# Start-up phase reordered: the relative-bias table and the transpose of the small parameter rows are issued earlier, around the input normalisation loop

A Trainium2 kernel in Tile, reviewed for correctness before it was run.

## The reference

~~~python
import math
import jax, jax.numpy as jnp
from jax import lax
import numpy as np
D_MODEL = 1024
BATCH = 1
SEQ = 512
DEPTH = 1
HEAD_DIM = 64
DIFF_HEADS = 4
DIFF_V_DIM = 2 * HEAD_DIM
DSA_HEADS = 4
DSA_LATENT = 128
DSA_V_DIM = 64
IDX_HEADS = 8
IDX_DIM = 32
DSA_TOPK_MAX = 256
MOBA_HEADS = 4
MOBA_BLOCK = 256
MOBA_TOPK_MAX = 3
N_BUCKETS = 32
MAX_DISTANCE = 128
N_BIAS_HEADS = DIFF_HEADS + DSA_HEADS + MOBA_HEADS
D_FF = 4 * D_MODEL
Q_BLOCK = 128
MOBA_Q_CHUNK = 32
EPS = 1e-6
A_Q = DIFF_HEADS * 2 * HEAD_DIM
A_K = DIFF_HEADS * 2 * HEAD_DIM
A_V = DIFF_HEADS * DIFF_V_DIM
B_Q = DSA_HEADS * DSA_LATENT
B_KV = DSA_LATENT
B_IQ = IDX_HEADS * IDX_DIM
B_IK = IDX_DIM
B_IW = IDX_HEADS
C_QKV = MOBA_HEADS * HEAD_DIM
G_COLS = 3 * D_MODEL
SPLIT_SIZES = (A_Q, A_K, A_V, B_Q, B_KV, B_IQ, B_IK, B_IW, C_QKV, C_QKV, C_QKV, G_COLS)
IN_COLS = A_Q + A_K + A_V + B_Q + B_KV + B_IQ + B_IK + B_IW + 3 * C_QKV + G_COLS
kernel_name = 'hybrid_gated_diff_dsa_moba_block'
def rmsnorm(x, g):
    xf = x.astype(jnp.float32)
    y = xf * lax.rsqrt(jnp.mean(xf * xf, axis=-1, keepdims=True) + EPS)
    return y.astype(x.dtype) * g
def split_cols(p):
    out = []
    off = 0
    for n in SPLIT_SIZES:
        out.append(p[..., off:off + n])
        off += n
    return out
def t5_bucket(dist):
    max_exact = N_BUCKETS // 2
    n = jnp.maximum(dist, 0)
    nf = jnp.maximum(n, 1).astype(jnp.float32)
    large = max_exact + (jnp.log(nf / max_exact) / math.log(MAX_DISTANCE / max_exact)
                         * (N_BUCKETS - max_exact)).astype(jnp.int32)
    large = jnp.minimum(large, N_BUCKETS - 1)
    return jnp.where(n < max_exact, n, large)
def diff_attention(q, k, v, lam, lam_init, subln_g, bias_a):
    B, S, H = q.shape[0], q.shape[1], q.shape[2]
    E = v.shape[-1]
    kpos = jnp.arange(S)
    scale = HEAD_DIM ** -0.5
    bias_t = bias_a.T
    def block(i):
        q0 = i * Q_BLOCK
        qb = lax.dynamic_slice_in_dim(q, q0, Q_BLOCK, axis=1)
        qpos = q0 + jnp.arange(Q_BLOCK)
        dist = qpos[:, None] - kpos[None, :]
        bias = bias_t[:, t5_bucket(dist)]
        logits = jnp.einsum('bqhmd,bkhmd->bhmqk', qb, k).astype(jnp.float32) * scale + bias[None, :, None]
        logits = jnp.where(dist >= 0, logits, -jnp.inf)
        p = jax.nn.softmax(logits, axis=-1)
        attn = p[:, :, 0] - lam * p[:, :, 1]
        return jnp.einsum('bhqk,bkhe->bqhe', attn.astype(v.dtype), v)
    o = lax.map(block, jnp.arange(S // Q_BLOCK))
    o = jnp.moveaxis(o, 0, 1).reshape(B, S, H, E)
    o = rmsnorm(o, subln_g) * (1.0 - lam_init)
    return o.reshape(B, S, H * E)
def dsa_attention(q_lat, kv_lat, iq, ik, iw, w_uv, bias_b):
    B, S, H, R = q_lat.shape
    topk = min(DSA_TOPK_MAX, S // 4)
    kpos = jnp.arange(S)
    bidx = jnp.arange(B)[:, None, None]
    hidx = jnp.arange(H)[None, None, :, None]
    bias_t = bias_b.T
    idx_scale = (IDX_HEADS ** -0.5) * (IDX_DIM ** -0.5)
    def block(i):
        q0 = i * Q_BLOCK
        qpos = q0 + jnp.arange(Q_BLOCK)
        qb = lax.dynamic_slice_in_dim(q_lat, q0, Q_BLOCK, axis=1)
        iqb = lax.dynamic_slice_in_dim(iq, q0, Q_BLOCK, axis=1)
        iwb = lax.dynamic_slice_in_dim(iw, q0, Q_BLOCK, axis=1)
        causal = qpos[:, None] >= kpos[None, :]
        s_idx = jax.nn.relu(jnp.einsum('bqhd,bkd->bqhk', iqb, ik))
        score = jnp.einsum('bqhk,bqh->bqk', s_idx, iwb).astype(jnp.float32) * idx_scale
        score = jnp.where(causal[None], score, -jnp.inf)
        _, sel = lax.top_k(score, topk)
        dist = qpos[None, :, None] - sel
        valid = dist >= 0
        kv_sel = kv_lat[bidx, sel]
        logits = jnp.einsum('bqhr,bqkr->bqhk', qb, kv_sel).astype(jnp.float32) * (R ** -0.5)
        bias = bias_t[hidx, t5_bucket(dist)[:, :, None, :]]
        logits = jnp.where(valid[:, :, None, :], logits + bias, -jnp.inf)
        p = jax.nn.softmax(logits, axis=-1)
        return jnp.einsum('bqhk,bqkr->bqhr', p.astype(kv_sel.dtype), kv_sel)
    o = lax.map(block, jnp.arange(S // Q_BLOCK))
    o = jnp.moveaxis(o, 0, 1).reshape(B, S, H, R)
    o = jnp.einsum('bshr,hre->bshe', o, w_uv)
    return o.reshape(B, S, H * DSA_V_DIM)
def moba_attention(q, k, v, bias_c):
    B, S, H, Dh = q.shape
    nb = -(-S // MOBA_BLOCK)
    sp = nb * MOBA_BLOCK
    pad = ((0, 0), (0, sp - S), (0, 0), (0, 0))
    k_bh = jnp.pad(k, pad).reshape(B, nb, MOBA_BLOCK, H, Dh).transpose(0, 3, 1, 2, 4)
    v_bh = jnp.pad(v, pad).reshape(B, nb, MOBA_BLOCK, H, Dh).transpose(0, 3, 1, 2, 4)
    k_mean = jnp.mean(k_bh, axis=3)
    topb = min(MOBA_TOPK_MAX, nb)
    bias_t = bias_c.T
    bi = jnp.arange(B)[:, None, None, None]
    hi = jnp.arange(H)[None, :, None, None]
    hi5 = jnp.arange(H)[None, :, None, None, None]
    blk_ids = jnp.arange(nb)
    in_blk = jnp.arange(MOBA_BLOCK)
    scale = Dh ** -0.5
    def chunk(i):
        q0 = i * MOBA_Q_CHUNK
        qpos = q0 + jnp.arange(MOBA_Q_CHUNK)
        j = q0 // MOBA_BLOCK
        qc = lax.dynamic_slice_in_dim(q, q0, MOBA_Q_CHUNK, axis=1).transpose(0, 2, 1, 3)
        gate = jnp.einsum('bhqd,bhnd->bhqn', qc, k_mean).astype(jnp.float32)
        gate = jnp.where(blk_ids < j, gate, -jnp.inf)
        _, sel = lax.top_k(gate, topb)
        sel_valid = sel < j
        k_sel = k_bh[bi, hi, sel]
        v_sel = v_bh[bi, hi, sel]
        lp = jnp.einsum('bhqd,bhqnkd->bhqnk', qc, k_sel).astype(jnp.float32) * scale
        dist_p = qpos[None, None, :, None, None] - (sel[..., None] * MOBA_BLOCK + in_blk)
        lp = lp + bias_t[hi5, t5_bucket(dist_p)]
        lp = jnp.where(sel_valid[..., None], lp, -jnp.inf).reshape(B, H, MOBA_Q_CHUNK, topb * MOBA_BLOCK)
        k_own = lax.dynamic_slice_in_dim(k_bh, j, 1, axis=2)[:, :, 0]
        v_own = lax.dynamic_slice_in_dim(v_bh, j, 1, axis=2)[:, :, 0]
        lo = jnp.einsum('bhqd,bhkd->bhqk', qc, k_own).astype(jnp.float32) * scale
        dist_o = qpos[:, None] - (j * MOBA_BLOCK + in_blk)[None, :]
        lo = jnp.where(dist_o >= 0, lo + bias_t[:, t5_bucket(dist_o)][None], -jnp.inf)
        p = jax.nn.softmax(jnp.concatenate([lp, lo], axis=-1), axis=-1)
        pp = p[..., :topb * MOBA_BLOCK].reshape(B, H, MOBA_Q_CHUNK, topb, MOBA_BLOCK)
        po = p[..., topb * MOBA_BLOCK:]
        o = (jnp.einsum('bhqnk,bhqnkd->bhqd', pp.astype(v.dtype), v_sel)
             + jnp.einsum('bhqk,bhkd->bhqd', po.astype(v.dtype), v_own))
        return o.transpose(0, 2, 1, 3)
    o = lax.map(chunk, jnp.arange(S // MOBA_Q_CHUNK))
    return jnp.moveaxis(o, 0, 1).reshape(B, S, H * Dh)
def setup_inputs(seed: int = 0) -> dict:
    key = jax.random.key(seed)
    ks = jax.random.split(key, 20)
    def nrm(k, shape, s):
        return jax.random.normal(k, shape, jnp.float32) * s
    return {
        'x': nrm(ks[0], (BATCH, SEQ, D_MODEL), 1.0),
        'c': nrm(ks[1], (BATCH, D_MODEL), 1.0),
        'rel_bias': nrm(ks[2], (N_BUCKETS, N_BIAS_HEADS), 0.5),
        'ada_w': nrm(ks[3], (DEPTH, D_MODEL, 6 * D_MODEL), D_MODEL ** -0.5),
        'ada_b': nrm(ks[4], (DEPTH, 6 * D_MODEL), 0.02),
        'norm_mix': 1.0 + nrm(ks[5], (DEPTH, D_MODEL), 0.02),
        'w_in': nrm(ks[6], (DEPTH, D_MODEL, IN_COLS), D_MODEL ** -0.5),
        'gate_b': nrm(ks[7], (DEPTH, G_COLS), 0.02),
        'diff_lambda': nrm(ks[8], (DEPTH, 4, HEAD_DIM), 0.1),
        'diff_subln': 1.0 + nrm(ks[9], (DEPTH, DIFF_V_DIM), 0.02),
        'dsa_kv_norm': 1.0 + nrm(ks[10], (DEPTH, DSA_LATENT), 0.02),
        'dsa_w_uv': nrm(ks[11], (DEPTH, DSA_HEADS, DSA_LATENT, DSA_V_DIM), DSA_LATENT ** -0.5),
        'w_br_a': nrm(ks[12], (DEPTH, A_V, D_MODEL), A_V ** -0.5),
        'w_br_b': nrm(ks[13], (DEPTH, DSA_HEADS * DSA_V_DIM, D_MODEL), (DSA_HEADS * DSA_V_DIM) ** -0.5),
        'w_br_c': nrm(ks[14], (DEPTH, C_QKV, D_MODEL), C_QKV ** -0.5),
        'w_o': nrm(ks[15], (DEPTH, D_MODEL, D_MODEL), D_MODEL ** -0.5),
        'norm_mlp': 1.0 + nrm(ks[16], (DEPTH, D_MODEL), 0.02),
        'w_ff1': nrm(ks[17], (DEPTH, D_MODEL, D_FF), D_MODEL ** -0.5),
        'w_ff2': nrm(ks[18], (DEPTH, D_FF, D_MODEL), D_FF ** -0.5),
        'norm_final': 1.0 + nrm(ks[19], (D_MODEL,), 0.02),
    }
def reference(x, c, rel_bias, ada_w, ada_b, norm_mix, w_in, gate_b, diff_lambda, diff_subln,
              dsa_kv_norm, dsa_w_uv, w_br_a, w_br_b, w_br_c, w_o, norm_mlp, w_ff1, w_ff2,
              norm_final):
    B, S, _ = x.shape
    bias_tab = rel_bias.astype(jnp.float32)
    bias_a = bias_tab[:, :DIFF_HEADS]
    bias_b = bias_tab[:, DIFF_HEADS:DIFF_HEADS + DSA_HEADS]
    bias_c = bias_tab[:, DIFF_HEADS + DSA_HEADS:]
    cond = jax.nn.silu(c)
    for l in range(DEPTH):
        mod = (cond @ ada_w[l] + ada_b[l]).reshape(B, 6, D_MODEL)[:, :, None, :]
        shift1, scale1, gate1 = mod[:, 0], mod[:, 1], mod[:, 2]
        shift2, scale2, gate2 = mod[:, 3], mod[:, 4], mod[:, 5]
        u = rmsnorm(x, norm_mix[l]) * (1.0 + scale1) + shift1
        aq, ak, av, bq, bkv, biq, bik, biw, cq, ck, cv, g = split_cols(u @ w_in[l])
        lam_init = 0.8 - 0.6 * math.exp(-0.3 * l)
        dl = diff_lambda[l].astype(jnp.float32)
        lam = jnp.exp(jnp.sum(dl[0] * dl[1])) - jnp.exp(jnp.sum(dl[2] * dl[3])) + lam_init
        y_a = diff_attention(aq.reshape(B, S, DIFF_HEADS, 2, HEAD_DIM),
                             ak.reshape(B, S, DIFF_HEADS, 2, HEAD_DIM),
                             av.reshape(B, S, DIFF_HEADS, DIFF_V_DIM),
                             lam, lam_init, diff_subln[l], bias_a) @ w_br_a[l]
        y_b = dsa_attention(bq.reshape(B, S, DSA_HEADS, DSA_LATENT),
                            rmsnorm(bkv, dsa_kv_norm[l]),
                            biq.reshape(B, S, IDX_HEADS, IDX_DIM), bik, biw,
                            dsa_w_uv[l], bias_b) @ w_br_b[l]
        y_c = moba_attention(cq.reshape(B, S, MOBA_HEADS, HEAD_DIM),
                             ck.reshape(B, S, MOBA_HEADS, HEAD_DIM),
                             cv.reshape(B, S, MOBA_HEADS, HEAD_DIM), bias_c) @ w_br_c[l]
        gates = jax.nn.sigmoid(g + gate_b[l]).reshape(B, S, 3, D_MODEL)
        merged = gates[:, :, 0] * y_a + gates[:, :, 1] * y_b + gates[:, :, 2] * y_c
        x = x + gate1 * (merged @ w_o[l])
        u2 = rmsnorm(x, norm_mlp[l]) * (1.0 + scale2) + shift2
        h = jnp.square(jax.nn.relu(u2 @ w_ff1[l]))
        x = x + gate2 * (h @ w_ff2[l])
    return rmsnorm(x, norm_final)
_drawn_inputs = setup_inputs
def setup_inputs(seed=0):
    import zlib
    import numpy as np
    out = dict(_drawn_inputs(seed))
    spreads = {}
    factors = {'norm_mix': 5.567,
     'gate_b': 8.0,
     'diff_lambda': 2.851,
     'diff_subln': 34.745,
     'dsa_kv_norm': 8.0,
     'norm_mlp': 11.762,
     'norm_final': 23.559}
    for name, (base, spread) in spreads.items():
        noise = np.random.default_rng([zlib.crc32(name.encode()), seed]).standard_normal(out[name].shape)
        drawn = base * np.exp(spread * noise) if base else spread * noise
        out[name] = __import__('jax').numpy.asarray(drawn.astype(out[name].dtype))
    for name, factor in factors.items():
        out[name] = (out[name] * factor).astype(out[name].dtype)
    return out
~~~

## The kernel before

This version passed the check below.

Parts that the change does not touch are left out, as marked.

~~~python
import math
from collections import deque
from contextlib import ExitStack
from itertools import chain, islice
import numpy as np
import concourse.bass as bass
import concourse.tile as tile
from concourse import mybir
from concourse.masks import make_identity
from concourse._compat import with_exitstack
F32 = mybir.dt.float32
F32R = mybir.dt.float32r
AF = mybir.ActivationFunctionType
ALU = mybir.AluOpType
AX = mybir.AxisListType
PSUM = bass.MemoryType.PSUM
S = 512
D = 1024
NT = 4
KT = 8
NEG = -1.0e30
TAKEN = -3.0e38
EPS = 1e-6
N_BUCKETS = 32
MAX_DISTANCE = 128
# ... lines 26 to 101 left out
def block_kernel(ctx: ExitStack, tc: tile.TileContext, x, c, rel_bias, ada_w, ada_b, norm_mix, w_in,
# ... lines 103 to 109 left out
    const = ctx.enter_context(tc.tile_pool(name="const", bufs=1))
    small = ctx.enter_context(tc.tile_pool(name="small", bufs=8))
    wp = ctx.enter_context(tc.tile_pool(name="wp", bufs=2))
    big = ctx.enter_context(tc.tile_pool(name="big", bufs=4))
    ps = ctx.enter_context(tc.tile_pool(name="ps", bufs=1, space=PSUM))
    dram = ctx.enter_context(tc.tile_pool(name="dram", bufs=1, space=bass.MemoryType.DRAM))
    ctx.enter_context(tc.manual_schedule())
    flow = Flow()
    NEVER = 1 << 30
    banks = {"mm": 2, "S": 3, "T": 1, "O": 2}
    def bank(tag, name):
        return ps.tile([128, 512], F32, tag=tag, name=name, bufs=banks[tag])
    def big_tile(name, dt=F32, shape=(128, 8, 512)):
        return big.tile(list(shape), dt, tag="big", name=name)
    def s1(name, w=1):
        return small.tile([128, w], F32, tag=f"s{w}", name=name)
# ... lines 126 to 157 left out
    NG = 8
    PRODUCTS = (1, 5, 7, 6, 2, 3, 4)
# ... lines 160 to 165 left out
    for q in range(2):
        for g in (NG - 2, NG - 1):
            add_f2(g, q)
    order = list(chunks)
    raws, parts = {}, {}
    def fetch(i, pieces=1):
        if i >= len(order) or order[i] in raws or chunks[order[i]][0] is None:
            return
        src, a, b = chunks[order[i]]
        raw = wp.tile([128, a, b], F32, tag="raw", name=f"raw_{order[i]}")
        for p in range(pieces):
            sl = slice(p * a // pieces, (p + 1) * a // pieces)
            nc.sync.dma_start(raw[:, sl], src[:, sl])
        raws[order[i]] = raw
    def split_hi(i, p, pieces=2, pool=None):
        if i >= len(order):
            return
        n = order[i]
        _, a, b = chunks[n]
        if p == 0 and pool:
            both = pool.tile([128, 5120], F32R, tag="acc", name=f"hl_{n}")
            parts[n] = tuple(both[:, j * a * b:(j + 1) * a * b].rearrange("p (a b) -> p a b", a=a) for j in range(2))
        elif p == 0:
            parts[n] = (wp.tile([128, a, b], F32R, tag="hi", name=f"hi_{n}"),
                        wp.tile([128, a, b], F32R, tag="lo", name=f"lo_{n}"))
        sl = slice(p * a // pieces, (p + 1) * a // pieces)
        nc.scalar.activation(parts[n][0][:, sl], raws[n][:, sl], AF.Copy)
    def split_lo(i, p, pieces=2, eng=None):
        if i >= len(order):
            return
        n = order[i]
        a = chunks[n][1]
        sl = slice(p * a // pieces, (p + 1) * a // pieces)
        if eng is None and n in ("bra1", "wo00"):
            eng = (nc.vector, nc.gpsimd)[p]
        if eng is None:
            eng = nc.gpsimd if n[0] in "cg" and n not in ("c0", "ga0", "ga1") or n in ("a2", "a1", "a3", "brb") else nc.vector
        eng.tensor_tensor(parts[n][1][:, sl], raws[n][:, sl], parts[n][0][:, sl].bitcast(F32),
                          op=ALU.subtract)
    def use(name, when=(2, 5, 7, 12)):
        i = order.index(name)
        fetch(i + 2)
        if i + 1 < len(order) and order[i + 1] not in parts:
            flow.at(when[0], lambda: split_hi(i + 1, 0))
            flow.at(when[1], lambda: split_hi(i + 1, 1))
            flow.at(when[2], lambda: split_lo(i + 1, 0))
            flow.at(when[3], lambda: split_lo(i + 1, 1))
        return parts[name]
    crow = const.tile([8, 128], F32, name="crow")
    nc.sync.dma_start(crow, c.rearrange("o (r p) -> (o r) p", p=128))
    ident = const.tile([128, 128], F32, name="ident")
    make_identity(nc, ident)
    eps = const.tile([128, 1], F32, name="eps")
    nc.vector.memset(eps, EPS)
    ones = const.tile([128, 1], F32, name="ones")
    nc.vector.memset(ones, 1.0)
    dl = const.tile([128, 2, 2, 64], F32, name="dl")
    rb = const.tile([33, 12], F32, name="rb")
    nc.vector.memset(rb, 0.0)
    nc.vector.memset(rb[32:33, :], 1.0)
    nc.gpsimd.dma_start(rb[0:32, :], rel_bias)
    C_NM, C_AB, C_GB, C_SUB, C_KVN, C_ALL = 0, 8, 56, 80, 81, 82
    vrow = const.tile([C_ALL, 128], F32, name="vrow")
    small_rows = [(C_NM, norm_mix, 8), (C_AB, ada_b, 48), (C_GB, gate_b, 24), (C_SUB, diff_subln, 1),
                  (C_KVN, dsa_kv_norm, 1)]
    start = ExitStack()
    st = start.enter_context(tc.tile_pool(name="st", bufs=1))
    oh = st.tile([33, 640], F32, name="oh")
    nc.gpsimd.dma_start(oh, onehot)
    xt = big_tile("xt", shape=(128, 4, 1024))
    for t in range(NT):
        nc.sync.dma_start(xt[:, t], x[t * 128:(t + 1) * 128])
    for r0, src, n in small_rows:
        nc.gpsimd.dma_start(vrow[r0:r0 + n], src.rearrange("o (r p) -> (o r) p", p=128))
    QS = order[:3]
    SHARES = ((0, 2), (2, 4), (4, 6), (6, 8))
    ada = {}
    for n in QS:
        pool, tag = (st, "") if n == "b1" else (wp, "raw")
        raws[n] = pool.tile([128, 8, 256], F32, tag=tag or "raw1", name=f"raw_{n}")
    def fetch_share(q):
        k0, k1 = SHARES[q]
        n, c0 = (k1 - k0) * 128, k0 * 128
        ada[q] = st.tile([128, 8, 2, 256], F32, tag="ada", name=f"ada{q}", bufs=2)[:, :, :, 0:n]
        if n == 128:
            for g in range(2):
                for sl in range(2):
                    nc.sync.dma_start(ada[q][:, 4 * g:4 * g + 4, sl, :], rows(ada_w, g * 512, 4, sl * 1024 + c0, n))
        else:
            for k in range(KT):
                nc.sync.dma_start(ada[q][:, k], ada_w[k * 128:(k + 1) * 128, 0:2048].rearrange(
                    "p (s c) -> p s c", s=2)[:, :, c0:c0 + n])
        for name in QS:
            nc.sync.dma_start(raws[name][:, k0:k1], chunks[name][0][:, k0:k1])
    for q in range(2):
        fetch_share(q)
    vcol = const.tile([128, C_ALL], F32, name="vcol")
    cond = const.tile([128, 8], F32, name="cond")
    le = const.tile([128, 2], F32, name="le")
    nlam = const.tile([128, 1], F32, name="nlam")
    lam_init = 0.8 - 0.6 * math.exp(-0.0)
    xnT = big_tile("xnT")
    junk = st.tile([128, 1024], F32, name="junk")
    xss = [s1(f"ss{t}") for t in range(NT)]
    xtp = {}
    def x_square(t):
        nc.scalar.activation(junk, xt[:, t], AF.Square, accum_out=xss[t])
    def x_norm(t):
        nc.scalar.activation(xss[t], xss[t], AF.Sqrt, bias=eps, scale=1.0 / D)
        nc.vector.reciprocal(xss[t], xss[t])
        nc.vector.tensor_scalar(xt[:, t], xt[:, t], xss[t], None, op0=ALU.mult)
    def x_turn(t):
        for g in range(2):
            tp = xtp[t, g] = bank(("S", "O")[g], f"xtp{t}{g}")
            for k in range(4):
                nc.tensor.transpose(tp[:, k * 128:(k + 1) * 128],
                                    xt[:, t, (4 * g + k) * 128:(4 * g + k + 1) * 128], ident)
    def x_copy(t):
        for g in range(2):
            dst = xnT[:, 4 * g:4 * g + 4, t * 128:(t + 1) * 128]
            srcv = xtp[t, g].rearrange("p (k q) -> p k q", k=4)
            if g == 0:
                nc.vector.tensor_copy(dst, srcv)
            else:
                nc.scalar.activation(dst, srcv, AF.Copy)
    ab = const.tile([128, 2, 8], F32, name="ab")
    vmod = vcol[:, C_AB:C_AB + 16].rearrange("p (s k) -> p s k", s=2)
    uh = big_tile("uh", F32R)
    ul = big_tile("ul", F32R)
    gsum = {}
    def mod_sums(q, ks):
        n = 128 * (SHARES[q][1] - SHARES[q][0])
        m = 2 if q else 4
        if 0 in ks:
            gsum[q] = [st.tile([128, 2, 256], F32, tag=f"gsum{i}", name=f"gsum{q}{i}", bufs=2)[:, :, 0:n]
                       for i in range(m)]
        for k in ks:
            acc, src = gsum[q][k % m], ada[q][:, k]
            if k < m:
                nc.scalar.activation(acc, src, AF.Copy, scale=cond[:, k:k + 1])
            else:
                nc.vector.scalar_tensor_tensor(acc, src, cond[:, k:k + 1], acc, op0=ALU.mult, op1=ALU.add)
        if KT - 1 in ks and q:
            nc.vector.tensor_tensor(gsum[q][0], gsum[q][0], gsum[q][1], op=ALU.add)
    def mod_columns(q):
        k0, k1 = SHARES[q]
        nk = k1 - k0
        gps = bank("S", f"gps{q}")
        tiles = gsum[q][:1] if q else gsum[q]
        for i, g in enumerate(tiles):
            if not q:
                warm(5)
            for s in range(2):
                for k in range(nk):
                    nc.tensor.matmul(gps[:, s * nk + k:s * nk + k + 1], g[:, s, k * 128:(k + 1) * 128], ones,
                                     start=i == s == k == 0, stop=i == len(tiles) - 1, skip_group_check=True)
        ks = slice(k0, k1)
        nc.vector.tensor_tensor(ab[:, :, ks], gps[:, 0:2 * nk].rearrange("p (s k) -> p s k", s=2), vmod[:, :, ks],
                                op=ALU.add)
        nc.vector.scalar_tensor_tensor(ab[:, 1, ks], ab[:, 1, ks], 1.0, vcol[:, C_NM + k0:C_NM + k1],
                                       op0=ALU.add, op1=ALU.mult)
    def make_u(dst, k):
        nc.scalar.activation(dst, xnT[:, k], AF.Identity, bias=ab[:, 0, k:k + 1], scale=ab[:, 1, k:k + 1])
    def make_uh(q):
        for k in range(*SHARES[q]):
            make_u(uh[:, k], k)
    def make_ul(q):
        uts = {k: st.tile([128, 512], F32, tag="ut", name=f"ut{k}", bufs=2) for k in range(*SHARES[q])}
        for k, ut in uts.items():
            make_u(ut, k)
        for k, ut in uts.items():
            nc.vector.tensor_tensor(ul[:, k], ut, uh[:, k].bitcast(F32), op=ALU.subtract)
    def split_share(q, names):
        ks = slice(*SHARES[q])
        for n in names:
            if n not in parts and n == "b1":
                both = st.tile([128, 2, 8, 256], F32R, name="hl_b1")
                parts[n] = (both[:, 0], both[:, 1])
            elif n not in parts:
                parts[n] = tuple(wp.tile([128, 8, 256], F32R, tag=t, name=f"{t}_{n}") for t in ("hi", "lo"))
            hi, lo = parts[n]
            nc.scalar.activation(hi[:, ks], raws[n][:, ks], AF.Copy)
            nc.vector.tensor_tensor(lo[:, ks], raws[n][:, ks], hi[:, ks].bitcast(F32), op=ALU.subtract)
    cps = bank("T", "cps")
    nc.tensor.transpose(cps[:, 0:8], crow, ident[0:8, 0:8])
    nc.scalar.activation(cond, cps[:, 0:8], AF.Exp, scale=-1.0)
    nc.scalar.activation(le[:, 0:1], eps, AF.Sqrt)
    nc.vector.tensor_scalar(cond, cond, 1.0, None, op0=ALU.add)
    nc.vector.reciprocal(cond, cond)
    nc.vector.tensor_tensor(cond, cond, cps[:, 0:8], op=ALU.mult)
    for t in range(NT + 2):
        if t < NT:
            x_square(t)
            x_norm(t)
        if t > 1:
            x_copy(t - 2)
        if t == NT - 1:
            mod_sums(0, range(4))
        if t == NT:
            vps = bank("T", "vps")
            nc.tensor.transpose(vps[:, 0:C_ALL], vrow, ident[0:C_ALL, 0:C_ALL])
            nc.scalar.activation(vcol, vps[:, 0:C_ALL], AF.Copy)
        if 0 < t <= NT:
            x_turn(t - 1)
    mod_sums(0, range(4, KT))
    tab = dram.tile([12, 640], F32, name="tab")
    tabw = [dram.tile([4, 128, 640], F32, name=f"tabw{g}") for g in range(3)]
    ts = st.tile([12, 640], F32, name="ts")
    def bias_table():
        for a, b, tag in ((0, 512, "S"), (512, 640, "T")):
            tps = bank(tag, f"tps{a}")
            nc.tensor.matmul(tps[0:12, 0:b - a], rb, oh[:, a:b], start=True, stop=True)
            nc.scalar.activation(ts[:, a:b], tps[0:12, 0:b - a], AF.Copy)
        nc.gpsimd.dma_start(tab, ts)
    first = {n: bank(tag, f"p_{n}") for n, tag in (("kv", "mm"), ("iq0", "mm"), ("iq1", "S"), ("ik", "S"),
                                                   ("bq00", "O"), ("bq01", "O"))}
    def b_part(n, q, ps=(0, 1, 2)):
        wh, wl = parts[QS[n]]
        names = (("kv", 0), ("iq0", 1)), (("iq1", 0), ("ik", 1)), (("bq00", 0), ("bq01", 1))
        for p in ps:
            w, u = ((wh, uh), (wl, uh), (wh, ul))[p]
            products = [(name, j, k) for name, j in names[n] for k in range(*SHARES[q])]
            if n == 0:
                products.sort(key=lambda e: e[2])
            for name, j, k in products:
                nc.tensor.matmul(first[name], w[:, k, j * 128:(j + 1) * 128], u[:, k],
                                 start=k == 0 and p == 0, stop=k == KT - 1 and p == 2)
                yield
    warm_ps = bank("T", "warm")
    def warm(n):
        for _ in range(n):
            nc.tensor.matmul(warm_ps[:, 0:128], ident, ident, start=True, stop=True)
    LAST = len(SHARES) - 1
    mod_columns(0)
    warm(5)
    split_share(0, QS[:1])
    mod_sums(1, (0, 1))
    make_uh(0)
    mod_sums(1, (2, 3))
    split_share(0, QS[1:])
    make_ul(0)
    bias_table()
    def first_two(q):
        return chain(b_part(0, q, (0, 1)), b_part(1, q, (0, 1)), b_part(0, q, (2,)), b_part(1, q, (2,)))
    for q in range(LAST):
        if q + 2 <= LAST:
            fetch_share(q + 2)
        mod_sums(q + 1, range(4, KT))
        rest = b_part(2, q)
        for _ in chain(first_two(q), islice(rest, 4)):
            pass
        split_share(q + 1, QS[:1])
        if q + 2 <= LAST:
            mod_sums(q + 2, (0, 1))
        mod_columns(q + 1)
        make_uh(q + 1)
        if q + 2 <= LAST:
            mod_sums(q + 2, (2, 3))
        split_share(q + 1, QS[1:])
        make_ul(q + 1)
        if q + 1 == LAST:
            fetch(3)
            fetch(4)
        for _ in rest:
            pass
    def spread_bias(g):
        nc.sync.dma_start(tabw[g], bass.AP(tensor=tab.tensor, offset=tab.offset + 4 * g * 640,
                                           ap=[[640, 4], [0, 128], [1, 640]]))
    for _ in first_two(LAST):
        pass
    start.close()
    att = ExitStack()
    at = att.enter_context(tc.tile_pool(name="at", bufs=1))
    def kv_tile(name, dt=F32):
        return at.tile([128, 512], dt, tag="kv", name=name, bufs=14)
    def p_tile(name, dt=F32):
        return at.tile([128, 512], dt, tag="P", name=name, bufs=5)
    def o_tile(name):
        return at.tile([128, 512], F32R, tag="o", name=name, bufs=8)
    def load_bias(h, pool=None, bufs=2):
        tt = (pool or at).tile([128, 512], F32, tag="T", name=f"T{h}", bufs=bufs)
        nc.sync.dma_start(tt, bass.AP(tensor=tabw[h // 4].tensor, offset=tabw[h // 4].offset + (h % 4) * 128 * 640 + 127,
                                      ap=[[639, 128], [1, 512]]))
        return tt
    def proj(name, chunk, j, evac, tag="mm"):
        dst = bank(tag, name)
        wh, wl = parts[chunk]
        cs = slice(j * 128, (j + 1) * 128)
        for k in range(KT):
            nc.tensor.matmul(dst, wh[:, k, cs], uh[:, k], start=k == 0, stop=False)
            yield
            nc.tensor.matmul(dst, wh[:, k, cs], ul[:, k], start=False, stop=False)
            yield
            nc.tensor.matmul(dst, wl[:, k, cs], uh[:, k], start=False, stop=k == KT - 1)
            if k == KT - 1:
                flow.at(2, lambda: evac(dst))
            yield
    def proj_chunk(chunk, evacs, when=(2, 5, 7, 12)):
        use(chunk, when)
        for j in range(2):
            yield from proj(f"p_{chunk}{j}", chunk, j, evacs[j])
    iqx = big_tile("iqx", F32R, (128, 4, 512))
    iqs = big_tile("iqs", F32R, (96, 8, 384))
    kst = at.tile([96, 512], F32R, tag="kst", name="kst")
    kl = p_tile("kl", F32R)
    iwr = p_tile("iwr")
    iw = const.tile([128, 32], F32, name="iw")
    def put_iq(g, p):
        nc.scalar.activation(iqx[:, 2 * g], p, AF.Copy)
        nc.vector.tensor_tensor(iqx[:, 2 * g + 1], p, iqx[:, 2 * g].bitcast(F32), op=ALU.subtract)
        for r in range(4):
            for b, part in enumerate((0, 1, 0)):
                (nc.gpsimd if r < 2 else nc.sync).dma_start(iqs[32 * b:32 * b + 32, 4 * g + r].bitcast(F32),
                                  iqx[32 * r:32 * r + 32, 2 * g + part, 128:512].bitcast(F32))
    put_iq(0, first["iq0"])
    chunk_bq1 = order.index("bq1")
    for pc in range(2):
        split_hi(chunk_bq1, pc)
        split_lo(chunk_bq1, pc)
    kvT = kv_tile("kvT")
    nc.scalar.activation(kvT, first["kv"], AF.Copy)
    p_ik = first["ik"]
    nc.scalar.activation(kst[0:32], p_ik[0:32], AF.Copy)
    nc.vector.tensor_tensor(kl[0:32], p_ik[0:32], kst[0:32].bitcast(F32), op=ALU.subtract)
    nc.scalar.activation(iwr[32:40], p_ik[32:40], AF.Copy, scale=0.0625)
    nc.sync.dma_start(kst[32:64].bitcast(F32), kst[0:32].bitcast(F32))
    nc.sync.dma_start(kst[64:96].bitcast(F32), kl[0:32].bitcast(F32))
    put_iq(1, first["iq1"])
    for _ in b_part(2, LAST):
        pass
    bq = [None] * 4
    def put_bq(i):
        def evac(p):
            bq[i] = kv_tile(f"bq{i}")
            nc.scalar.activation(bq[i], p, AF.Copy, scale=128 ** -0.5)
        return evac
    put_bq(0)(first["bq00"])
    put_bq(1)(first["bq01"])
    def iw_turn():
        iwp = bank("T", "iwp")
        for i in range(1, 4):
            nc.tensor.transpose(iwp[:, 8 * i:8 * i + 8], iwr[32:40, i * 128:(i + 1) * 128], ident[32:40, 32:40])
        nc.vector.tensor_copy(iw[:, 8:32], iwp[:, 8:32])
    cmask = at.tile([128, 512], F32, tag="T", name="cmask", bufs=2)
    nc.gpsimd.memset(cmask, 0.0)
    nc.gpsimd.affine_select(out=cmask, in_=cmask, compare_op=ALU.is_ge, fill=NEG, base=384,
                            pattern=[[-1, 512]], channel_multiplier=1)
    kvt, kvnT = kv_tile("kvt"), kv_tile("kvnT")
    kss = s1("kss", 4)
    kb = {}
    def kv1():
        kb["a"] = bank("T", "tpk")
        for t in range(NT):
            nc.tensor.transpose(kb["a"][:, t * 128:(t + 1) * 128], kvT[:, t * 128:(t + 1) * 128], ident)
    def kv2():
        kjunk = p_tile("kjunk")
        for t in range(NT):
            nc.scalar.activation(kjunk[:, 0:128], kb["a"][:, t * 128:(t + 1) * 128], AF.Square,
                                 accum_out=kss[:, t:t + 1])
        nc.scalar.activation(kss, kss, AF.Sqrt, bias=eps, scale=1.0 / 128)
    def kv3():
        nc.vector.reciprocal(kss, kss)
        for t in range(NT):
            nc.vector.tensor_scalar(kvt[:, t * 128:(t + 1) * 128], kb["a"][:, t * 128:(t + 1) * 128],
                                    kss[:, t:t + 1], None, op0=ALU.mult)
    def kv4():
        kb["b"] = bank("T", "tpk2")
        for t in range(NT):
            nc.tensor.transpose(kb["b"][:, t * 128:(t + 1) * 128], kvt[:, t * 128:(t + 1) * 128], ident)
    def kv5():
        nc.vector.tensor_scalar(kvnT, kb["b"], vcol[:, C_KVN:C_KVN + 1], None, op0=ALU.mult)
    flow.side.extend([kv1, kv2, kv3, lambda: None, kv4, kv5, iw_turn])
    flow.run(proj_chunk("bq1", [put_bq(2), put_bq(3)], (14, 18, 26, 32)))
    sc = [None] + [at.tile([128, 128 * (i + 1)], F32, tag=f"sc{i}", name=f"sc{i}") for i in range(1, 4)]
    rel = {}
    def index_product(h, i):
        def fn():
            w = 128 * (i + 1)
            sp = bank("S", f"is{h}{i}")
            nc.tensor.matmul(sp[:, 0:w], iqs[:, h, (i - 1) * 128:i * 128], kst[:, 0:w], start=True, stop=True)
            r = rel[h, i] = p_tile(f"ir{h}{i}")
            nc.scalar.activation(r[:, 0:w], sp[:, 0:w], AF.Relu)
        return fn
    def index_sum(h, i):
        def fn():
            w = 128 * (i + 1)
            nc.vector.scalar_tensor_tensor(sc[i], rel[h, i][:, 0:w], iw[:, 8 * i + h:8 * i + h + 1],
                                           cmask[:, 512 - w:] if h == 0 else sc[i], op0=ALU.mult, op1=ALU.add)
        return fn
    def best(i):
        def fn():
            rel[i] = s1(f"m8_{i}", 8)
            nc.vector.max(rel[i], sc[i])
        return fn
    def take(i):
        return lambda: nc.vector.match_replace(sc[i], rel[i], sc[i], TAKEN)
    def mask(i):
        return lambda: nc.vector.tensor_scalar(sc[i], sc[i], TAKEN, NEG, op0=ALU.not_equal, op1=ALU.mult)
    pairs = [(h, i) for h in range(8) for i in range(1, 4)]
    for n in range(len(pairs) + 2):
        if n < len(pairs):
            flow.fill.append(index_product(*pairs[n]))
        if n >= 2:
            flow.fill.append(index_sum(*pairs[n - 2]))
    for rnd in range(16):
        for i in range(1, 4):
            flow.fill.append(best(i))
        for i in range(1, 4):
            flow.fill.append(take(i))
    flow.fill.extend([mask(i) for i in range(1, 4)])
    flow.every = 2
    cx = {}
    def put_c(j, k):
        def evac(p):
            t = cx[j, k] = kv_tile(f"c{j}{k}")
            nc.scalar.activation(t, p, AF.Copy, scale=0.125 if j == 0 else 1.0)
            if j == 2:
                flow.at(9, lambda: turn(t, k))
        return evac
    def turn(t, k):
        tp = bank("T", f"cvp{k}")
        for q in range(NT):
            nc.tensor.transpose(tp[:, q * 128:(q + 1) * 128], t[:, q * 128:(q + 1) * 128], ident)
        cx[2, k] = kv_tile(f"cv{k}")
        nc.scalar.activation(cx[2, k], tp, AF.Copy)
    nc.sync.dma_start(dl, bass.AP(tensor=diff_lambda.tensor, offset=diff_lambda.offset,
                                  ap=[[0, 128], [128, 2], [64, 2], [1, 64]]))
    def lam():
        nc.vector.tensor_tensor(dl[:, :, 0, :], dl[:, :, 0, :], dl[:, :, 1, :], op=ALU.mult)
        nc.vector.tensor_reduce(le, dl[:, :, 0, :], axis=AX.X, op=ALU.add)
        nc.scalar.activation(le, le, AF.Exp)
        nc.vector.scalar_tensor_tensor(nlam, le[:, 1:2], -lam_init, le[:, 0:1], op0=ALU.add, op1=ALU.subtract)
    bias = {}
    mo = ExitStack()
    mt = mo.enter_context(tc.tile_pool(name="mt", bufs=1))
# ... lines 601 to 617 left out
    def transposes(name, p, w):
        tp = bank("T", f"tp{name}")
        for j in range(w // 128):
            nc.tensor.transpose(tp[:, j * 128:(j + 1) * 128], p[:, j * 128:(j + 1) * 128], ident)
        return tp
    def pt_copy(name, tp, w):
        pt = at.tile([128, 512], F32, tag="PT", name=f"PT{name}", bufs=2)
        nc.scalar.activation(pt[:, 0:w], tp[:, 0:w], AF.Copy)
        return pt
    def split_ps(name, src):
        hi, lo = o_tile(f"{name}h"), o_tile(f"{name}l")
        nc.scalar.activation(hi, src, AF.Copy)
        nc.vector.tensor_tensor(lo, src, hi.bitcast(F32), op=ALU.subtract)
        return hi, lo
# ... lines 632 to 657 left out
    def gates(name, br):
        z = zs[name] = big_tile(f"z{name}")
        def put(cc):
            return lambda p: nc.scalar.activation(z[:, cc], p, AF.Identity,
                                                  bias=vcol[:, C_GB + 8 * br + cc:C_GB + 8 * br + cc + 1])
        for g in range(4):
            yield from proj_chunk(f"g{name}{g}", [put(2 * g), put(2 * g + 1)],
# ... lines 665 to 753 left out
    M = zs["c"]
# ... lines 755 to 757 left out
    def put_v(t, p):
        av[t] = kv_tile(f"av{t}")
        nc.scalar.activation(av[t], p, AF.Copy)
    flow.every = 2
    PAIR = ((0, 3, 6, 12), (50, 54, 58, 62))
# ... lines 763 to 770 left out
    ap_ = att.enter_context(tc.tile_pool(name="ada", bufs=1))
    mod = dram.tile([4, 1024], F32, name="mod")
    todo = [(g, q, k) for g in range(2) for q in range(4) for k in range(KT)]
    ach, accs = {}, {}
    def ada_fetch(n):
        if n < len(todo):
            g, q, k = todo[n]
            c0 = 2048 + g * 2048 + q * 512
            ach[n] = ap_.tile([128, 512], F32, tag="ch", name=f"adch{n}", bufs=4)
            nc.sync.dma_start(ach[n], ada_w[k * 128:(k + 1) * 128, c0:c0 + 512])
    def ada_step(n):
        def fn():
            g, q, k = todo[n]
            ada_fetch(n + 3)
            if k == 0 and q == 0:
                accs[g] = ap_.tile([128, 4, 512], F32, tag="acc", name=f"adacc{g}")
# ... lines 787 to 793 left out
    def ada_rows(g):
        def fn():
            mb = mbs[g] = ap_.tile([128, 512], F32, tag="mb", name=f"mb{g}", bufs=1)
# ... lines 797 to 822 left out
    wuv = const.tile([128, 4, 64], F32, name="wuv")
# ... lines 824 to 826 left out
    def make_tm(h, i):
        if i > 0:
            w = 128 * (i + 1)
            tms[h, i] = at.tile([128, 512], F32, tag="tm", name=f"tm{h}{i}", bufs=2)
            nc.gpsimd.tensor_tensor(tms[h, i][:, 0:w], bias[4 + h][:, 512 - w:], sc[i], op=ALU.add)
    for h in range(4):
# ... lines 833 to 837 left out
        def after(h=h, pr=pr, hh=hh):
            t = {}
            def f1():
                t["o"] = p_tile(f"olat{h}")
                nc.scalar.activation(t["o"], olb[h], AF.Copy, scale=vcol[:, C_KVN:C_KVN + 1])
            def f2():
                if hh == 0:
# ... lines 845 to 861 left out
    def put_a(j, k):
        def evac(p):
            ax[j, k] = kv_tile(f"a{j}{k}")
            nc.scalar.activation(ax[j, k], p, AF.Copy, scale=0.125 if j < 2 else 1.0)
        return evac
    gen = chain(gates("b", 1), *[proj_chunk(f"a{j}", [put_a(j, 0), put_a(j, 1)]) for j in (0, 2)])
# ... lines 868 to 916 left out
    oss = const.tile([128, 4, NT], F32, name="oss")
    oats = {}
    def diff_end(h):
# ... lines 920 to 925 left out
        def f2():
            junk = at.tile([128, 512], F32, tag="tm", name=f"oj{h}", bufs=2)
# ... lines 928 to 939 left out
    def diff_turn(h):
        oats[h] = bank("S", f"oat{h}")
        for i in range(NT):
            qs = slice(i * 128, (i + 1) * 128)
            nc.tensor.transpose(oats[h][:, qs], heads[h][:, qs], ident)
    def diff_split(h):
        of = at.tile([128, 512], F32, tag="tm", name=f"of{h}", bufs=2)
        nc.scalar.activation(of, oats[h], AF.Copy, scale=vcol[:, C_SUB:C_SUB + 1])
        oa[h] = split_ps(f"oa{h}", of)
    def diff_last(n):
# ... lines 950 to 967 left out
    def put_ya(cc, p):
        nc.vector.tensor_tensor(za[:, cc], za[:, cc], p, op=ALU.mult)
        nc.vector.tensor_tensor(M[:, cc], M[:, cc], za[:, cc], op=ALU.add)
        nc.scalar.activation(mh[:, cc], M[:, cc], AF.Copy)
        flow.at(4, lambda: nc.gpsimd.tensor_tensor(ml[:, cc], M[:, cc], mh[:, cc].bitcast(F32), op=ALU.subtract))
    flow.run(branch("a", oa, 4, put_ya))
    flow.flush()
    att.close()
    post = ctx.enter_context(tc.tile_pool(name="post", bufs=1))
    mixing = ExitStack()
    mx = mixing.enter_context(tc.tile_pool(name="mx", bufs=1))
    def bcast(pool, name, src):
        t = pool.tile([128, 1024], F32, name=f"bc_{name}")
        nc.gpsimd.dma_start(t, bass.AP(tensor=src.tensor, offset=src.offset, ap=[[0, 128], [1, 1024]]))
        return t
    x1 = mx.tile([128, 4, 1024], F32, name="x1")
    x1d = dram.tile([S, D], F32, name="x1d")
# ... lines 985 to 989 left out
    b2 = mx.tile([128, 8], F32, name="b2")
# ... lines 991 to 997 left out
    def put_x1(h):
        def evac(t, p):
            xs, ss = x1[:, t, hs(h)], sq[t]
            tt = mx.tile([128, 512], F32, tag="t5", name=f"ot{h}{t}", bufs=3)
# ... lines 1002 to 1017 left out
    def norm2(t):
        r = sq[t][:, 1:2]
        nc.vector.reciprocal(r, r)
        for g in range(2):
            tn = tns[t, g] = mx.tile([128, 512], F32, tag="tn", name=f"tn{t}{g}", bufs=4)
            nc.vector.scalar_tensor_tensor(tn, x1[:, t, hs(g)], r, a2[:, hs(g)], op0=ALU.mult, op1=ALU.mult)
    def turn2(t, g):
        tp = tps[t, g] = bank("S", f"u2p{t}{g}")
        for k in range(4):
            nc.tensor.transpose(tp[:, k * 128:(k + 1) * 128], tns[t, g][:, k * 128:(k + 1) * 128], ident)
    def split2(t, g):
        parts_ = [(tps[t, g][:, k * 128:(k + 1) * 128], b2[:, 4 * g + k:4 * g + k + 1],
# ... lines 1030 to 1044 left out
    def ff1(g, evac):
        for q in range(2):
            wh, wl = use(f"f1{g}{q}")
            plan(f"f1{g}{q}")
            for k in range(2):
                f = 2 * q + k
                dst = bank(("mm", "O")[f % 2], f"pf{g}{f}")
                cs = slice(k * 128, (k + 1) * 128)
                for i in range(KT):
                    nc.tensor.matmul(dst, wh[:, i, cs], u2h[:, i], start=i == 0, stop=False)
                    yield
                    nc.tensor.matmul(dst, wh[:, i, cs], u2l[:, i], start=False, stop=False)
                    yield
                    nc.tensor.matmul(dst, wl[:, i, cs], u2h[:, i], start=False, stop=i == KT - 1)
                    if i == KT - 1:
                        flow.at(1, lambda f=f, dst=dst: evac(g, f, dst))
                    yield
    def ff1_halves(g, evac, between):
        dst = [bank(("O", "mm")[f // 2], f"pf{g}{f}") for f in range(4)]
        for half in range(2):
# ... lines 1065 to 1067 left out
            for q in range(2):
                wh, wl = use(f"f1{g}{q}", (20, 24, 28, 34)) if half == 0 or q == 1 else parts[f"f1{g}{q}"]
                for k in range(2):
                    f = 2 * q + k
                    cs = slice(k * 128, (k + 1) * 128)
                    n = 0
                    for i in range(KT):
                        for a, b in ((wh, u2h), (wh, u2l), (wl, u2h)):
                            nc.tensor.matmul(dst[f][:, ts_], a[:, i, cs], b[:, i, ts_], start=n == 0, stop=n == 23)
# ... lines 1077 to 1083 left out
    HE, HA = (t.rearrange("p (l i s c) -> p l i s c", l=2, i=4, s=2) for t in (he, ha))
# ... lines 1085 to 1087 left out
    def begin_strassen():
        mixing.close()
        sb.append(strassen.enter_context(tc.tile_pool(name="sb", bufs=1)))
        R["HQ"] = sb[0].tile([128, 2, 4, 3, 256], F32R, name="hq")
        for n in ("11", "12", "21", "22"):
            R[n] = sb[0].tile([128, 4, 512], F32, name=f"w2_{n}")
# ... lines 1094 to 1104 left out
    def t3(s, pc):
        if pc == 0:
            T3[s] = raws[f"p{s}7"] = wp.tile([128, 4, 512], F32, tag="raw", name=f"t3_{s}")
# ... lines 1108 to 1128 left out
    def split_a(dst, i, src):
        nc.scalar.activation(dst[:, 0, i], src, AF.Copy)
        return lambda: nc.vector.tensor_tensor(dst[:, 1, i], src, dst[:, 0, i].bitcast(F32), op=ALU.subtract)
    def put_a(g, f, p):
        i = (4 * (g % 2) + f) // 2
        pv = p.rearrange("p (s c) -> p s c", s=2)
        if f % 2 == 0:
            e = ef["e"] = sb[0].tile([128, 3, 256], F32, tag="e", name=f"e{g}{f}")
# ... lines 1137 to 1142 left out
        else:
            e = ef["e"]
            o = sb[0].tile([128, 5, 256], F32, tag="o", name=f"o{g}{f}")
# ... lines 1146 to 1156 left out
    def product(s, n, dst):
# ... lines 1158 to 1163 left out
        def evac(t):
            c = blocks[0][:, block, t]
            if s == 0 and n not in (6, 7):
                nc.scalar.activation(c, dst[t], AF.Copy)
            else:
                nc.vector.tensor_tensor(c, c, dst[t], op=op)
# ... lines 1170 to 1187 left out
    def end_strassen():
        strassen.close()
        fin = ctx.enter_context(tc.tile_pool(name="fin", bufs=1))
        x1f = fin.tile([128, 4, 1024], F32, name="x1f")
# ... lines 1192 to 1207 left out
    def put_h(g, f, p):
        ht = hts[g]
        r = fin.tile([128, 512], F32, tag="r", name=f"r{g}{f}", bufs=2)
        nc.scalar.activation(r, p, AF.Relu)
        nc.scalar.activation(r, r, AF.Square)
        nc.scalar.activation(ht[:, f], r, AF.Copy)
        nc.vector.tensor_tensor(ht[:, 4 + f], r, ht[:, f].bitcast(F32), op=ALU.subtract)
    fsq = {t: s1(f"fs{t}", 4) for t in range(NT)}
    half_col = {0: 0, 512: 1, 768: 2}
    outs = {}
    def last_sum(t, p, c0, n):
        a = part_of(t, c0, n)
        tt = fin.tile([128, 512], F32, tag="t5", name=f"xt{t}{c0}", bufs=3)
# ... lines 1221 to 1224 left out
    def last_half(t, p):
        last_sum(t, p, 0, 512)
        fs = fsq[t]
        outs[t] = fin.tile([128, 1024], F32, tag="ot", name=f"out{t}", bufs=3)
# ... lines 1229 to 1233 left out
    def last_norm(t, col):
        o, r = outs[t], fsq[t][:, col:col + 1]
        nc.vector.reciprocal(r, r)
        nc.scalar.activation(o[:, hs(0)], part_of(t, 0, 512), AF.Copy, scale=r)
        nc.sync.dma_start(out[t * 128:(t + 1) * 128, hs(0)], o[:, hs(0)])
        nc.vector.scalar_tensor_tensor(o[:, hs(1)], part_of(t, 512, 512), r, nfb[:, hs(1)], op0=ALU.mult, op1=ALU.mult)
# ... lines 1240 to 1282 left out
    blocks.append(post.tile([128, 5120], F32, tag="acc", name="acc").rearrange("p (b t c) -> p b t c", b=5, t=2))
# ... lines 1284 to 1295 left out
_INS = ['x', 'c', 'rel_bias', 'ada_w', 'ada_b', 'norm_mix', 'w_in', 'gate_b', 'diff_lambda', 'diff_subln',
        'dsa_kv_norm', 'dsa_w_uv', 'w_br_a', 'w_br_b', 'w_br_c', 'w_o', 'norm_mlp', 'w_ff1', 'w_ff2',
        'norm_final']
_OUTS = [((1, 512, 1024), 'float32')]
def kernel(**inputs):
# ... lines 1301 to 1305 left out
    for name, a in given:
        arrays[f"in_{name}_dram"] = a
        args.append(nc.dram_tensor(f"in_{name}_dram", a.shape, mybir.dt.from_np(a.dtype), kind="ExternalInput").ap())
    for i, (shape, dtype) in enumerate(_OUTS):
        args.append(nc.dram_tensor(f"out_{i}_dram", shape, mybir.dt.from_np(np.dtype(dtype)),
# ... lines 1311 to 1316 left out
~~~

## The change

The bias table needs only `rb` and `oh`, which arrive early, so its two matmuls, its evacuation and its store to `tab` move ahead of the `x` loop, while TensorE and ScalarE still wait for `x`. The transpose of `vrow` into `vcol` moves one trip earlier, to `t == NT - 1`, ahead of the first `mod_sums`. This takes the work off the path between `make_ul(0)` and the first projections and makes the modulation columns available sooner. The arithmetic stays the same.

~~~diff
--- before.py
+++ after.py
@@ -352,23 +352,8 @@
     nc.scalar.activation(le[:, 0:1], eps, AF.Sqrt)
     nc.vector.tensor_scalar(cond, cond, 1.0, None, op0=ALU.add)
     nc.vector.reciprocal(cond, cond)
     nc.vector.tensor_tensor(cond, cond, cps[:, 0:8], op=ALU.mult)
-    for t in range(NT + 2):
-        if t < NT:
-            x_square(t)
-            x_norm(t)
-        if t > 1:
-            x_copy(t - 2)
-        if t == NT - 1:
-            mod_sums(0, range(4))
-        if t == NT:
-            vps = bank("T", "vps")
-            nc.tensor.transpose(vps[:, 0:C_ALL], vrow, ident[0:C_ALL, 0:C_ALL])
-            nc.scalar.activation(vcol, vps[:, 0:C_ALL], AF.Copy)
-        if 0 < t <= NT:
-            x_turn(t - 1)
-    mod_sums(0, range(4, KT))
     tab = dram.tile([12, 640], F32, name="tab")
     tabw = [dram.tile([4, 128, 640], F32, name=f"tabw{g}") for g in range(3)]
     ts = st.tile([12, 640], F32, name="ts")
     def bias_table():
@@ -376,8 +361,23 @@
             tps = bank(tag, f"tps{a}")
             nc.tensor.matmul(tps[0:12, 0:b - a], rb, oh[:, a:b], start=True, stop=True)
             nc.scalar.activation(ts[:, a:b], tps[0:12, 0:b - a], AF.Copy)
         nc.gpsimd.dma_start(tab, ts)
+    bias_table()
+    for t in range(NT + 2):
+        if t < NT:
+            x_square(t)
+            x_norm(t)
+        if t > 1:
+            x_copy(t - 2)
+        if t == NT - 1:
+            vps = bank("T", "vps")
+            nc.tensor.transpose(vps[:, 0:C_ALL], vrow, ident[0:C_ALL, 0:C_ALL])
+            nc.scalar.activation(vcol, vps[:, 0:C_ALL], AF.Copy)
+            mod_sums(0, range(4))
+        if 0 < t <= NT:
+            x_turn(t - 1)
+    mod_sums(0, range(4, KT))
     first = {n: bank(tag, f"p_{n}") for n, tag in (("kv", "mm"), ("iq0", "mm"), ("iq1", "S"), ("ik", "S"),
                                                    ("bq00", "O"), ("bq01", "O"))}
     def b_part(n, q, ps=(0, 1, 2)):
         wh, wl = parts[QS[n]]
@@ -403,9 +403,8 @@
     make_uh(0)
     mod_sums(1, (2, 3))
     split_share(0, QS[1:])
     make_ul(0)
-    bias_table()
     def first_two(q):
         return chain(b_part(0, q, (0, 1)), b_part(1, q, (0, 1)), b_part(0, q, (2,)), b_part(1, q, (2,)))
     for q in range(LAST):
         if q + 2 <= LAST:
~~~

## The check

The check is the build for the chip, then a run in the instruction-level simulator with its race detector on. The run must end, and the outputs must be finite and agree with the reference within bounds. The ways it can end:

A. it passes
B. a data race: two accesses to the same memory (SBUF, PSUM or DRAM) that nothing orders, a PSUM bank conflict among them
C. a semaphore race: a wait that different increments can meet, or an increment or clear that is not ordered with a wait and can change what the wait sees
D. deadlock or hang: instructions wait on each other for ever, whether the build finds the cycle, the simulator stops, or the run times out
E. NaN or inf turns up in an output or on the way
F. wrong values: finite, but they differ from the reference by more than the check allows
G. a read of memory that was never written or still holds another tile's data, or an access out of bounds
H. the build refuses the kernel: no space, an operand or instruction that the hardware rules do not allow, or a check of the builder such as low-precision accumulation
I. the chip stops the program with an error

## The review, before the run

The schedule is manual, so each engine keeps program order. A slot fault would therefore need a tile whose last access comes after the next tenant's first write. The diff only moves code, so the main risks are bank tenancy, definition order and data readiness.

**Bank T (one slot). This deserves the least trust.**
- The old order of first writes was `cps`, `vps`, `warm`, `tps512`. The new order is `cps`, `tps512`, `vps`, `warm`.
- The last read of `cps` is `nc.vector.tensor_tensor(cond, cond, cps[:, 0:8], op=ALU.mult)`, which stands above the new `bias_table()` call.
- `tps512` is read once, by the `ts[:, 512:640]` copy inside `bias_table`. That read precedes `vps`.
- `vps` is read once, into `vcol`, straight after its transpose and before any `warm`.
- `warm_ps` is first written in `mod_columns(0)`. The visible uses end with the `warm(5)` after it, and the next T tenant is `tpk` in `kv1`. In the old order a use of `warm` after `bias_table` would have closed a cycle on the single T slot, and that version passed.
- No cycle is possible here.

**Bank S (three slots).**
- `tps0` now comes first and is copied to `ts` at once.
- The `xtp[t, 0]` tiles follow, with at most two live, because `x_copy(t - 2)` precedes `x_turn(t - 1)`.
- Then come `gps0`, `iq1`, `ik` and `gps1` to `gps3`. `iq1` and `ik` hold two slots for a long time and each `gps` takes the third, as before. Removing `tps0` from just before `iq1` only relaxes this.
- O and mm are untouched.

**Written-bits.**
- The `tps` matmuls use `start=True, stop=True` and only `[0:12]` is read.
- `vps` is a transpose that writes all 82 columns read from it.
- `gps0` writes 128 partitions, and its first matmul has `start`. By the PSUM page of the Trainium skill that clears the whole bank in all four quadrants, so a different previous tenant leaves nothing behind.

**Inputs of `bias_table`.**
- `rb` has two memsets and a load of rows 0 to 31, and row 32 is set to one. `oh` is loaded whole.
- Both loads are issued on gpsimd before the call, and Tile orders the matmul after them. No read meets unwritten bytes.

**Engine order.**
- The gpsimd queue still issues `rb`, `oh`, five row loads, then `nc.gpsimd.dma_start(tab, ts)`. The visible code puts no other gpsimd DMA between the old and new places.
- The store waits for ScalarE, which waits for TensorE, which waits for loads issued earlier. Nothing waits on later work. The `vrow` loads also precede the `tab` store.

**`tab` and `ts`.**
- `tab` is written once and read by `spread_bias`, which is defined after the share loop. Moving the write earlier only widens the gap.
- The same tile tracking as before orders the raw-AP read. `ts` belongs to `st`, which closes much later.

**`vcol`.**
- `vmod` is a view taken earlier. The first reader is `mod_columns(0)`, after the loop, so the write still precedes every read.
- `mod_sums(0, ...)` needs only `cond` and `ada[0]`.

**Names and space.**
- `tab`, `tabw`, `ts`, `rb`, `oh` and `bank` all exist before the call. `bias_table` does not use `warm`.
- `vps` is local to its trip. No tile is added or resized, so pool sizes are the same.

**Numerics.**
- The operands and the order of every sum are identical. The extra `AF.Copy` position affects no value.

The remaining doubt is in the omitted lines: a hidden ordering that depended on the old position of `tab`, or another use of `warm`. The earlier pass and the direction of the move argue against both.

A 95%, B 1%, C 0.5%, D 1.5%, E 0.3%, F 0.5%, G 0.6%, H 0.5%, I 0.1%.

Forecast: A

## The result

The version passed the check.

## An earlier try

An earlier version of this change produced NaN or inf:

~~~text
NonfiniteError: tab_232 has 327680 nan elements, 100%
~~~

From that version to this one:

~~~diff
--- before.py
+++ after.py
@@ -347,42 +347,42 @@
             nc.scalar.activation(hi[:, ks], raws[n][:, ks], AF.Copy)
             nc.vector.tensor_tensor(lo[:, ks], raws[n][:, ks], hi[:, ks].bitcast(F32), op=ALU.subtract)
     cps = bank("T", "cps")
     nc.tensor.transpose(cps[:, 0:8], crow, ident[0:8, 0:8])
     nc.scalar.activation(cond, cps[:, 0:8], AF.Exp, scale=-1.0)
     nc.scalar.activation(le[:, 0:1], eps, AF.Sqrt)
     nc.vector.tensor_scalar(cond, cond, 1.0, None, op0=ALU.add)
     nc.vector.reciprocal(cond, cond)
     nc.vector.tensor_tensor(cond, cond, cps[:, 0:8], op=ALU.mult)
-    for t in range(NT + 2):
-        if t < NT:
-            x_square(t)
-            x_norm(t)
-        if t > 1:
-            x_copy(t - 2)
-        if t == NT - 1:
-            mod_sums(0, range(4))
-        if t == NT:
-            vps = bank("T", "vps")
-            nc.tensor.transpose(vps[:, 0:C_ALL], vrow, ident[0:C_ALL, 0:C_ALL])
-            nc.scalar.activation(vcol, vps[:, 0:C_ALL], AF.Copy)
-        if 0 < t <= NT:
-            x_turn(t - 1)
-    mod_sums(0, range(4, KT))
     tab = dram.tile([12, 640], F32, name="tab")
     tabw = [dram.tile([4, 128, 640], F32, name=f"tabw{g}") for g in range(3)]
     ts = st.tile([12, 640], F32, name="ts")
     def bias_table():
         for a, b, tag in ((0, 512, "S"), (512, 640, "T")):
             tps = bank(tag, f"tps{a}")
             nc.tensor.matmul(tps[0:12, 0:b - a], rb, oh[:, a:b], start=True, stop=True)
             nc.scalar.activation(ts[:, a:b], tps[0:12, 0:b - a], AF.Copy)
         nc.gpsimd.dma_start(tab, ts)
+    bias_table()
+    for t in range(NT + 2):
+        if t < NT:
+            x_square(t)
+            x_norm(t)
+        if t > 1:
+            x_copy(t - 2)
+        if t == NT - 1:
+            vps = bank("T", "vps")
+            nc.tensor.transpose(vps[:, 0:C_ALL], vrow, ident[0:C_ALL, 0:C_ALL])
+            nc.scalar.activation(vcol, vps[:, 0:C_ALL], AF.Copy)
+            mod_sums(0, range(4))
+        if 0 < t <= NT:
+            x_turn(t - 1)
+    mod_sums(0, range(4, KT))
     first = {n: bank(tag, f"p_{n}") for n, tag in (("kv", "mm"), ("iq0", "mm"), ("iq1", "S"), ("ik", "S"),
                                                    ("bq00", "O"), ("bq01", "O"))}
     def b_part(n, q, ps=(0, 1, 2)):
         wh, wl = parts[QS[n]]
         names = (("kv", 0), ("iq0", 1)), (("iq1", 0), ("ik", 1)), (("bq00", 0), ("bq01", 1))
         for p in ps:
             w, u = ((wh, uh), (wl, uh), (wh, ul))[p]
             products = [(name, j, k) for name, j in names[n] for k in range(*SHARES[q])]
             if n == 0:
~~~

## Which parts matter

Each of these was run through the same check:

- the change without its part at lines 356 to 370 (from `for t in range(NT + 2):`) of the kernel before: passed the check
- the change without its part at lines 407 to 407 (from `bias_table()`) of the kernel before: passed the check

## Why

**The producer of `tab` is still called, once, before its reader.** `spread_bias(g)` reads `tab` with `ap=[[640, 4], [0, 128], [1, 640]]`, and the only visible write of `tab` is `nc.gpsimd.dma_start(tab, ts)` inside `bias_table()`. The change deletes the call after `make_ul(0)` and adds one right under the function.

The earlier try decides that this pairing matters. The diff from it to this version adds `bias_table()` above the loop. That diff shows no call after `make_ul(0)`, so the earlier try had neither visible call. It failed with `tab_232 has 327680 nan elements, 100%`. That count is 4 × 128 × 640, the size of one `spread_bias` access; `tab` itself has only 7680 elements. The simulator fills unwritten memory with NaN, so a table that nobody wrote reads as NaN everywhere.

**A surplus call is harmless.** With the part at line 407 left out of the change, the old call stays and `bias_table()` runs twice. That passed. The second call computes the same `ts` from the same `rb` and `oh` and stores it again. It takes bank T after `warm_ps`, and no later `warm` follows in the visible code, because `mod_columns` warms only under `if not q:`.

**A surplus loop passes too.** With the part at lines 356 to 370 left out, the old loop stays and the normalisation runs before and after the table. That passed.
- The second pass scales rows whose mean square is already about 1, so it multiplies by nearly 1.
- `mod_sums(0, range(4))` starts each sum again with `AF.Copy` into new tiles instead of adding to the old ones.
- Both runs show that a duplicate passes the check. Neither tests the insertion alone.

**Bank T, one slot.** First writes now run `cps`, `tps512`, `vps`, `warm`, then `tpk` much later. Each tenant's last reader stands before the next first write:
- `cps` ends at `nc.vector.tensor_tensor(cond, cond, cps[:, 0:8], op=ALU.mult)`.
- `tps512` ends at the copy into `ts`.
- `vps` ends at the copy into `vcol`.

Calling `bias_table()` between the transpose into `cps` and the `AF.Exp` that reads it would put the `tps512` copy ahead of that pending reader of `cps` on ScalarE, with a likely deadlock (not run).

**Bank S, three slots.** `tps0` is copied to `ts` before the loop. Inside the loop `x_copy(t - 2)` precedes `x_turn(t - 1)`, so one `xtp[t, 0]` awaits its copy at a time. `iq1` and `ik` then hold two slots and each later `gps` takes the third.

**`vcol`.** It is written at `t == NT - 1`, and its first visible reader is `mod_columns(0)`, after the loop. Moving the `vps` lines below that call would put the read of `vcol` ahead of its write (not run).

**Queues.** `rb`, `oh` and the five `vrow` loads are issued on gpsimd before the `tab` store. The store waits on work that stands earlier in program order (the `rb` and `oh` loads, the `crow` load, the memsets and the `cps` chain), so no circle forms.

**Not settled.** No run separates the move of `vps` from the rest, no timing is given, and the call sites of `spread_bias` are among the omitted lines.

## On a chip

The Trainium skill's page "DMA: Bandwidth & Descriptors" says that a DMA reading what an earlier DMA wrote is ordered only by a wait on the first one's completion semaphore. On a chip, `spread_bias` therefore depends on the generated wait after the `tab` store, and the simulator pass is the only evidence for that wait. Whether the earlier start saves time is shown by nothing here.

## The review in hindsight

The forecast of A was right. The deciding step was the walk along the single T slot: "`cps`, `tps512`, `vps`, `warm`", with the last reader of each tenant named before the next first write. The check that `rb`, `oh` and the row loads are issued ahead of the early call closed the uninitialised read and the queue circle.

The review's line "`tab` is written once and read by `spread_bias`" is the point on which the earlier try turned: without a write, everything the reported access covered was NaN. The review stated it correctly, though only as a remark on ordering.

Its remaining doubt, "another use of `warm`", can be narrowed from visible code. `mod_columns` calls `warm(5)` only for share 0, and the run with the old call kept shows that a T tenant at that place does no harm. "At most two live" for `xtp` is a loose bound, since the code order leaves one awaiting its copy. Neither point touches the verdict.

## What to carry to other kernels

When a change moves a call that produces a table, check that the deletion and the insertion both landed; in the earlier try neither call was visible and the reported tensor was 100% NaN. Compare the element count in a NaN message with the access patterns that read the tensor, since it can point at the reader and not at the tensor's own size. For a one-slot PSUM tag, list the tenants in the new order and name each one's last access, read or write. A leftover duplicate can pass when the repeated work starts afresh or changes almost nothing, so a pass does not prove that the old copy is gone.
